# A change to a kernel

A Trainium2 kernel in raw Bass. Each change is traced through the code before it is run; then its result is given, and at the end why.

## The inputs

From the reference program:

~~~python
D_MODEL = 1024
BATCH = 1
SEQ = 512
DEPTH = 2
MEM_LEN = 256
N_MIXERS = 3
HEAD_DIM = 64
N_MIX_HEADS = 12
MIX_WIDTH = N_MIX_HEADS * HEAD_DIM
N_MEM_HEADS = 4
MEM_WIDTH = N_MEM_HEADS * HEAD_DIM
OUT_WIDTH = MIX_WIDTH + MEM_WIDTH
Q_BLOCK = 128
MLA_Q_RANK = 256
MLA_KV_RANK = 128
MLA_NOPE_DIM = 64
MLA_ROPE_DIM = 32
MLA_QK_DIM = MLA_NOPE_DIM + MLA_ROPE_DIM
MLA_V_DIM = 64
ROPE_THETA = 10000.0
MOBA_BLOCK = 256
MOBA_TOPK = 3
D_FF = 2816
CONV_WIDTH = 3
EPS = 1e-6
POS_OFFSET_MAX = 1024
FOX_IN = 3 * MIX_WIDTH + N_MIX_HEADS + MEM_WIDTH
MLA_IN = MLA_Q_RANK + MLA_KV_RANK + MLA_ROPE_DIM + MEM_WIDTH
MOBA_IN = 3 * MIX_WIDTH + MEM_WIDTH
DEPTH_2 = 1
ATTN_WIDTH = D_MODEL // 2
N_Q_HEADS = ATTN_WIDTH // HEAD_DIM
N_KV_HEADS = N_Q_HEADS // 4
Q_PER_KV = N_Q_HEADS // N_KV_HEADS
WINDOW = 128
BLOCK = 128
CONV_CH = D_MODEL // 4
CONV_WIDTH_2 = 31
MEM_WIDTH_2 = D_MODEL // 4
N_MEM_HEADS_2 = MEM_WIDTH_2 // HEAD_DIM
MIX_WIDTH_2 = ATTN_WIDTH + CONV_CH + MEM_WIDTH_2
def setup_inputs(seed=0):
    out = dict(first_inputs(seed))
    for name, value in second_inputs(seed + 1).items():
        if name != "x":
            out[name + "_2"] = value
    return out
def setup_inputs(seed=0):
    import zlib
    import numpy as np
    out = dict(_drawn_inputs(seed))
    spreads = {}
    factors = {'mem_norm': 8.0,
     'mem_q_gain': 8.0,
     'mem_k_gain': 8.0,
     'fox_q_gain': 4.802,
     'fox_k_gain': 4.248,
     'mla_qa_norm': 8.0,
     'mla_kva_norm': 5.012,
     'mla_q_gain': 8.0,
     'mla_k_gain': 8.0,
     'ffn_conv_b': 5.217,
     'g_ffn1_2': 3.58,
     'g_mix_2': 3.976,
     'g_q_2': 8.0,
     'g_k_2': 8.0,
     'sinks_2': 200.0,
     'b_dw_2': 33.816,
     'g_conv_ln_2': 30.685,
     'b_conv_ln_2': 64.0,
     'g_mem_2': 8.0,
     'g_mq_2': 8.0,
     'g_mk_2': 8.0,
     'g_ffn2_2': 3.858}
    for name, (base, spread) in spreads.items():
        noise = np.random.default_rng([zlib.crc32(name.encode()), seed]).standard_normal(out[name].shape)
        drawn = base * np.exp(spread * noise) if base else spread * noise
        out[name] = jnp.asarray(drawn.astype(out[name].dtype))
    for name, factor in factors.items():
        out[name] = (out[name] * factor).astype(out[name].dtype)
    return out
~~~

## The kernel

This version passes the check below. Parts that the changes do not touch are left out, as marked.

~~~python
from contextlib import ExitStack
import numpy as np
from concourse import mybir
F32 = mybir.dt.float32
F32R = mybir.dt.float32r
BF16 = mybir.dt.bfloat16
I32 = mybir.dt.int32
ALU = mybir.AluOpType
ACT = mybir.ActivationFunctionType
AX = mybir.AxisListType.X
T = 512
MEM = 256
D = 1024
KC = D // 128
# ... lines 15 to 18 left out
NEG = -1.0e30
# ... lines 20 to 24 left out
PI = float(np.pi)
C1 = 6.28125
C2 = float(np.float32(int((2 * np.pi - C1) * 2 ** 20) / 2 ** 20))
C3 = float(2 * np.pi - C1 - C2)
# ... lines 29 to 42 left out
def weight_plan():
    t = []
    def out(name, layer, col, rows=8, row0=0):
        for k in range(rows):
            t.append((name, layer, row0 + 128 * k, col))
# ... lines 48 to 121 left out
    at, n = {}, 0
    for name, k in PARAMS:
        at[name] = n
# ... lines 125 to 141 left out
def size_of(x, cols=1):
    n = 1
    for k in x.shape[cols:]:
# ... lines 145 to 148 left out
class Trial:
    def __init__(self, name):
        self.name, self.parts, self.array = name, [Part("", 0, None)], None
# ... lines 152 to 156 left out
    def wait_ge(self, sem, value):
        self.parts[-1].waits_for(sem, value)
    def then_inc(self, sem, n):
        self.parts[-1].raises(sem, n)
        return self
# ... lines 162 to 169 left out
    def matmul(self, out, a, b, start, stop):
        rows, cols, n = a.shape[0], size_of(a), size_of(b)
        form = (rows > 64, cols > 64)
        t = self.shaped(form)
        if b.dtype == F32:
            own = 2 * max(0.109, n / 1200)
        else:
            own = max(n / 2400 + 0.013, 0.109 if b.dtype == F32R else 0.057)
        return self.took(t + (own / 2 if rows == 64 or out.shape[0] == 64 else own))
# ... lines 179 to 208 left out
    def dma_start(self, out, a):
        return self.took(max(0.47, size_of(out) / 586))
# ... lines 211 to 214 left out
LANDING = {"pe": 0.23, "dve": 0.17, "act": 0.19, "pool": 0.2, "sp": 2.0}
class Arranged:
    def __init__(self, trials, free, reach, chains):
# ... lines 218 to 220 left out
        for e, t in trials.items():
            t.parts = t.parts[:1] + [p for p in t.parts[1:] if p.does()]
            for i, p in enumerate(t.parts):
# ... lines 224 to 227 left out
        for x, (e, i, f) in enumerate(self.node):
# ... lines 229 to 231 left out
        self.after = [[] for _ in self.node]
        self.due = [[] for _ in self.node]
        for x, (e, i, f) in enumerate(self.node):
# ... lines 235 to 240 left out
        for e, t in trials.items():
            prev = {}
            for i, p in enumerate(t.parts):
# ... lines 244 to 248 left out
            if e in free:
                behind, now = [], []
                for i, p in enumerate(t.parts):
# ... lines 252 to 257 left out
        for x, d in enumerate(self.due):
# ... lines 259 to 266 left out
    def rank(self):
        left = [len(d) for d in self.due]
        order, open_ = [], [x for x, n in enumerate(left) if not n]
# ... lines 270 to 280 left out
    def run(self):
# ... lines 282 to 285 left out
        at, form = {e: None for e in engines}, {e: None for e in engines}
# ... lines 287 to 304 left out
        while any(todo.values()) or any(x is not None for x in at.values()):
            best = None
            for e in engines:
# ... lines 308 to 316 left out
                for n, i in enumerate(todo[e][:reach]):
# ... lines 318 to 363 left out
    def wait_ge(self, sem, value):
        if self.seen.get(sem, 0) < value:
            self.seen[sem] = value
            self.eng.wait_ge(sem, value)
# ... lines 368 to 375 left out
        self.n, self.at, self.of, self.before, self.need = n, -1, {}, {}, need
# ... lines 377 to 385 left out
        self.of[key], self.before[key] = slot, free
# ... lines 387 to 418 left out
    "pcopyb": ("pcopy.act",),
    "pvals": ("pvals.pe",),
    "psink": ("psink.act",),
    "precip": ("precip.dve",),
    "pwide": ("pwide.pool",),
    "pbcast": ("pbcast.pe",),
    "pspread": ("pspread.act",),
    "pmul": ("pmix.mul", "pmix.act"),
    "pmix": ("pmix.dve",),
    "memload": (),
    "project": ("project.dve",),
    "conv": ("conv.act", "conv.dve"),
    "gsilu": ("gated.silu",),
    "gmul": ("gated.mul",),
    "gated": ("gated.act", "gated.dve"),
    "silu": ("silu.act",),
    "down": ("down.dve",),
    "store": (),
    "angles": ("angles.dve",),
    "sines": ("sines.act",),
    "rtab": ("rtab.pool",),
    "krope": ("krope.pool",),
    "trope": ("trope.pool",),
    "qrope": ("qrope.dve",),
    "zero": ("zero.pool",),
    "glu_a": ("glu_a.act",),
    "glu_b": ("glu_b.dve",),
    "tap": ("tap.dve",),
    "centre": ("centre.pe", "centre.dve"),
    "lnsquare": ("lnsquare.act",),
    "spreadout": ("spreadout.pe",),
    "lnroot": ("lnroot.act",),
    "lnscale": ("lnscale.dve",),
    "lnlog": ("lnlog.act",),
    "lnsig": ("lnsig.dve", "lnsig.act"),
    "lnmul": ("lnmul.dve", "lnmul.act"),
    "lnlow": ("lnlow.dve",),
    "tables": (),
}
def program(nc, io):
    with ExitStack() as ctx:
        def sb(name, shape, dt=F32):
            return ctx.enter_context(nc.sbuf_tensor(name, shape, dt))
        def sem(name):
            return ctx.enter_context(nc.semaphore(name))
        PA, NPAR = param_plan()
        plan = weight_plan()
        n_units = (len(plan) + UT - 1) // UT
        home, prior = slot_plan(plan)
        unit_slice = [slice(0, unit_cols(plan, u)) for u in range(n_units)]
        CB = sb("CB", [128, 384], BF16)
        IDB, MCAUS, MPREV = (CB[:, 128 * i:128 * i + 128] for i in range(3))
        EPSC = sb("EPSC", [128, 2])
# ... lines 472 to 478 stand in the diff
        RAW = [sb(f"RAW{i}", [128, 128 * UT]) for i in range(NRAW)]
        WH = [sb(f"WH{i}", [128, 128 * UT], F32R) for i in range(NSPL)]
        WL = [sb(f"WL{i}", [128, 128 * UT], F32R) for i in range(NSPL)]
        CONST = sb("CONST", [128, 140], F32R)
        ONE = sb("ONE", [128, 2])
        IDENT, IDENTR, ONES2 = CONST[:, 0:128].bitcast(F32), CONST[:, 0:128], ONE[:, :]
        SEL = CONST[:, 128:140]
        ONES = ONE[:, 0:1].broadcast_to([128, 128])
        KRT = sb("KRT", [128, 4, 32])
        KS = sb("KS", [128, 4])
        POSI = sb("POSI", [128, 2, 4], I32)
        LATR = sb("LATR", [128, 4, 8])
        QR = sb("QR", [128, 5, 16])
        sb("FILL", [128, 512 - 16 - 136 - 128 - 16 - 32 - 80])
        ACC = sb("ACC", [128, T])
        early = ExitStack()
        MT = early.enter_context(nc.sbuf_tensor("MT", [128, 8, MEM], F32))
        early.close()
        early = ExitStack()
        MLA_ROT = [early.enter_context(nc.sbuf_tensor(f"MLA_ROT{i}", [128, 16, 32], F32)) for i in range(2)]
        early.close()
        HW = T + 30
        HX = [sb(f"HX{i}", [128, HW]) for i in range(2)]
        Q_ROT = [sb(f"Q_ROT{i}", [128, 16, 16]) for i in range(2)]
        K_ROT = [sb(f"K_ROT{i}", [128, 8, 16]) for i in range(2)]
        KRO = sb("KRO", [128, 4, 32])
        sb("FILL2", [128, 60])
        KMH, KML = (sb(n, [128, 2, 2, MEM], F32R) for n in ("KMH", "KML"))
        VMEM = sb("VMEM", [128, 2, 2, MEM])
        WH.append(KMH[:, 1, :, :].rearrange("p a b -> p (a b)"))
        WL.append(KML[:, 1, :, :].rearrange("p a b -> p (a b)"))
        RS = [sb(f"RS{i}", [128, T]) for i in range(2)]
        SQ = [sb(f"SQ{i}", [128, T]) for i in range(2)]
        TMP = [sb(f"TMP{i}", [128, T]) for i in range(3)]
        mixer, own = ExitStack(), ExitStack()
        def mb(name, shape, dt=F32, stack=mixer):
            return stack.enter_context(nc.sbuf_tensor(name, shape, dt))
        def wide_pair(name, shape):
            return tuple(mb(name + x, shape, F32R, own) for x in "HL")
        AOH, AOL = (mb(n, [128, KC, T], F32R) for n in ("AOH", "AOL"))
        PP = [mb(f"PP{i}", [128, T]) for i in range(4)]
        PT = [mb(f"PT{i}", [128, T]) for i in range(2)]
        tops = []
        YB = [mb(f"YB{i}", [128, 4, 256], F32, own) for i in range(2)]
        QP = [tuple(mb(f"{n}{i}", [128, T], F32R, own) for n in ("FQH", "FQL", "FKH", "FKL")) for i in range(2)]
        VP = [mb(f"VP{i}", [128, 4, 256], F32, own) for i in range(2)]
        CUM = mb("CUM", [128, T], F32R, own)
        for i in range(2):
            WH.append(mb(f"FWH{i}", [128, 128 * UT], F32R, own))
            WL.append(mb(f"FWL{i}", [128, 128 * UT], F32R, own))
        tops.append(nc.sbuf_base)
        own.close()
        own = ExitStack()
# ... lines 532 to 535 left out
        tops.append(nc.sbuf_base)
# ... lines 537 to 543 left out
        tops.append(nc.sbuf_base)
# ... lines 545 to 551 left out
        REST = sb("REST", [128, (max(tops) - nc.sbuf_base) // 4])
        PAR = sb("PAR", [128, NPAR])
        PSTAT = [sb(f"PSTAT{i}", [128, 2, 4, 4]) for i in range(2)]
        GATE = [sb(f"GATE{i}", [128, 4, 12]) for i in range(2)]
        PSA = ctx.enter_context(nc.psum_tensor("PSA", [128, 8, T], F32))
        PS = [PSA[:, i, :] for i in range(8)]
# ... lines 558 to 560 left out
        lo, hi = slice(0, 64), slice(64, 128)
        def par(name, i=0, rows=slice(0, 128), n=1):
# ... lines 563 to 566 left out
        s_mix, s_par, s_parb, s_const, s_cb, s_tri = (sem(n) for n in ("s_mix", "s_par", "s_parb", "s_const", "s_cb", "s_tri"))
# ... lines 568 to 671 left out
        class Group:
            def __init__(self, name, layer, col, rhs, freed, N=T, row0=0, ks=None):
                self.name, self.layer, self.col, self.rhs, self.N, self.row0 = name, layer, col, rhs, N, row0
# ... lines 675 to 679 left out
            def tile(self):
                n, k = tiles_at[0], self.ks[self.at]
                assert plan[n] == (self.name, self.layer, self.row0 + 128 * k, self.col), (plan[n], self.name, k)
# ... lines 683 to 706 left out
        class Wide:
# ... lines 708 to 714 left out
            def put(self, halves=1):
                width, n0, K = len(self.cols), tiles_at[0], len(self.parts)
                nt, share = len(self.outs) // halves, len(self.outs) // len(self.banks)
                for half in range(halves):
                    tokens = range(nt * half, nt * half + nt)
                    for k in range(K):
# ... lines 721 to 723 left out
                        final = half == halves - 1
                        if half == 0:
                            for x, c in enumerate(self.cols):
# ... lines 727 to 732 left out
                        step("wide", self.g, n=n, part=self.parts[k], outs=[(t, self.outs[t]) for t in tokens],
                             start=k == 0, stop=k == K - 1, raises=ends or k == K - 1,
                             banks=self.banks[half * len(self.banks) // halves:(half + 1) * len(self.banks) // halves],
                             share=share)
                        if k == K - 1 and not final:
                            done.mark("half", self.g, "dense")
# ... lines 739 to 746 left out
                        beat(nt * self.outs[0].shape[1] / T)
                        if k == K - 1:
                            yield half
        class Walk:
# ... lines 751 to 755 left out
            def put(self):
                u0, K = tiles_at[0] // UT, len(self.parts)
                for n, tokens in enumerate(self.passes):
# ... lines 759 to 762 left out
                    for k in range(K):
                        u = u0 + k
                        if not n:
                            for x, c in enumerate(self.cols):
# ... lines 767 to 784 left out
        def dense(name, layer, col, rhs, freed, N=T, row0=0):
            d = Group(name, layer, col, rhs, lambda g: freed, N, row0)
# ... lines 787 to 842 left out
        class Pair:
            def __init__(self, q, k, v, tiles, chunk, got, cum=None, sink=None, lag=3, wants=0, limit=T):
# ... lines 845 to 848 left out
                for i, (k0, nk, masks) in enumerate(tiles):
# ... lines 850 to 854 left out
            def scaled_by(self, R, col, got):
                self.roots = (R.rearrange("p (i h) -> p h i", h=4)[:, col:col + 2, :], got)
# ... lines 857 to 867 left out
        class Unit:
            def __init__(self, subs, banks, shared):
# ... lines 870 to 874 left out
                self.rows = slice(subs[0][0], subs[-1][0] + 1)
            def of(self, bufs, at, x):
                return bufs[at[0]][:, 256 * x:256 * x + self.width] if self.shared else bufs[at[x]][:, 0:self.width]
            def scores(self, xs, cols):
                a, b = self.banks
                if xs == slice(0, 2):
                    return PSA[:, a:b + 1, cols]
                return PS[self.banks[xs.start]][:, cols]
            def tops(self, xs, S):
                if self.even:
                    src = self.scores(xs, slice(0, self.width))
                    if len(self.subs) > 1:
                        form = "p h (i k) -> p h i k" if xs == slice(0, 2) else "p (i k) -> p i k"
                        src = src.rearrange(form, i=len(self.subs))
                    rows = self.rows if len(self.subs) > 1 else self.rows.start
                    return [(S[:, xs, 0, rows] if xs == slice(0, 2) else S[:, xs.start, 0, self.rows], src)]
                return [(S[:, xs, 0, i], self.scores(xs, slice(col, col + nk))) for i, col, k0, nk, masks in self.subs]
        class Pairs:
# ... lines 893 to 904 left out
            def score(self, n, u):
                job, key, jkey = self.jobs[n], (self.id, n, u), (self.id, n)
                if u == 0:
                    pstats.take(jkey, [("pwide.pool", jkey)])
                self.at[key] = t = Unit(job.units[u], pick_pair(att_ring), job.spare)
                held.update(t.banks)
                for x, b in enumerate(t.banks):
                    psum.take(("pscore", key, x), [("pexp.act", key + (x,))], b)
                step("pscore", key, job=job, u=u, t=t)
                S, tokens = PSTAT[pstats.of[jkey]], pstats.before[jkey]
                def rest():
                    need(job.roots[1] if job.roots else [])
                    for xs in ((slice(0, 2),) if t.joint else (slice(0, 1), slice(1, 2))):
                        step("pmax", key + (xs.start,), job=job, t=t, xs=xs, S=S, tile=key, before=tokens)
                    if job.sealed(u) and job.sink is not None:
                        step("psink", jkey, job=job, S=S, last=key + (0 if t.joint else 1,))
                    after(0.8 if job.spare else 0, exponents)
                def exponents():
# ... lines 923 to 926 left out
                    for x in range(2):
                        step("pexp", key + (x,), job=job, t=t, x=x, S=S, P=t.of(PP, t.P, x), before=tokens, src=PS[t.banks[x]],
# ... lines 929 to 931 left out
            def turn(self, n, u):
                job, key = self.jobs[n], (self.id, n, u)
# ... lines 934 to 936 left out
                for n_, b in enumerate(t.banks[0:t.parts]):
# ... lines 938 to 942 left out
                def copies():
                    if job.sealed(u):
# ... lines 945 to 956 left out
                after(0.5 if job.spare else 0.6, copies)
                return 0.25 * t.width / 128
            def values(self, n, u):
                job, key, jkey, ckey = self.jobs[n], (self.id, n, u), (self.id, n), (self.id, self.jobs[n].chunk)
# ... lines 961 to 964 left out
                step("pvals", key, job=job, u=u, jkey=jkey, t=t, PT=self.PT)
# ... lines 966 to 977 left out
            def recip(self, n):
                job, jkey = self.jobs[n], (self.id, n)
                S = PSTAT[pstats.of[jkey]]
                step("precip", jkey, job=job, S=S, last=self.end(n))
                i = tmp.take(("inv", jkey), [("pbcast.pe", jkey)])
                step("pwide", jkey, S=S, inv=TMP[i], before=tmp.before["inv", jkey])
            def mix(self, n):
                job, key = self.jobs[n], (self.id, self.jobs[n].chunk)
                free = self.free(job.chunk)
                need(free)
                F, h, l = TMP[tmp.of["pmix", key]], AOH[:, job.chunk, :], AOL[:, job.chunk, :]
# ... lines 989 to 997 left out
            def run_by_twos(self, first):
                rounds = [(n, us) for n, job in enumerate(self.jobs[0:first])
                          for us in [range(len(job.units))[i:i + 2] for i in range(0, len(job.units), 2)]]
# ... lines 1001 to 1037 left out
        CAUSAL = [(0, 128 * (i + 1), [(128 * i, MCAUS)]) for i in range(4)]
# ... lines 1039 to 1050 left out
        def projection(name, layer, order, first, late, rhs, norm, att):
# ... lines 1052 to 1073 left out
            for n, c in enumerate(range(3, KC)):
# ... lines 1075 to 1128 left out
        def mem_parts(c):
            s = slice(MEM * (c % 2), MEM * (c % 2) + MEM)
            return AOH[:, 2 + c // 2, s], AOL[:, 2 + c // 2, s]
        def mem_parts_late(c):
            s = slice(MEM * (c % 2), MEM * (c % 2) + MEM)
# ... lines 1134 to 1136 left out
        def wide(norm, name, cols, outs, banks, copies, use, freed=lambda g: [], take=lambda g: (None, []), halves=1, lag=3):
# ... lines 1138 to 1142 left out
            def evac(h):
# ... lines 1144 to 1149 left out
                step("evac", (g, h), copies=c[h * n:h * n + n], before=before,
                     got=[("totalc.act", norm.name), ("half" if h < halves - 1 else "dense", g)])
# ... lines 1152 to 1155 left out
        def walk(norm, name, cols, width, banks, passes, copies, use, take, lag=3):
# ... lines 1157 to 1171 left out
        def up(name, p, parts, copies, take, each):
# ... lines 1173 to 1176 left out
            for k in range(len(parts)):
                for x, c in enumerate(cols):
# ... lines 1179 to 1209 left out
        def by_heads(Y, nt, tables=None):
            y = [Y[:, 2 * h:2 * h + 2, :].rearrange("p t (x d) -> p (t x) d", d=64) for h in range(nt // 2)]
            cols = [slice(8 * h, 8 * h + 8) for h in range(nt // 2)]
# ... lines 1213 to 1221 left out
        def squares(g, F, h, got):
# ... lines 1223 to 1225 left out
            step("ssq", (g, h), src=src, Q=Q.rearrange("p (a b) -> p a b", a=src.shape[1]), before=sq.before["ssq", g, h],
# ... lines 1227 to 1253 left out
        def heads(g, F, got, dsts, h0=0, h1=None, lags=(2, 2, 3.5, 4, 2.5), S=None):
            h1, end = (len(F.squares), True) if h1 is None else (h1, h1 == len(F.squares))
            part = slice(h0, h1 if h1 < len(F.squares) else None)
# ... lines 1257 to 1286 left out
        def turn(g, x, got, dst, lag=1):
            ins, h, l, gain, free = dst
            rows, n = ins[0].shape[-1], 128 * len(ins)
# ... lines 1290 to 1297 left out
        def mem_kv(m, mem, banks, take):
# ... lines 1299 to 1303 left out
            wide(mem, name, (0, 128, 256, 384), [PS[b][:, :] for b in banks], banks,
                 lambda Y: [(Y[:, t, :], PS[b][:, 0:256], RX[:, 1 + m, t:t + 1]) for t, b in enumerate(banks)]
                 + [(VMEM[:, m, t, :], PS[b][:, 256:512], RX[:, 1 + m, t:t + 1]) for t, b in enumerate(banks)],
# ... lines 1307 to 1402 left out
        def lat_use(g, Y, h):
            step("krope", 0, got=("evac.act", (g, 0)))
            Yt = Y.rearrange("p (t x) d -> p t (x d)", t=4)
            for x, gain in enumerate((par("qa", 0), par("qa", 1), par("kva"))):
                after(3 + 0.6 * x, lambda x=x, gain=gain: turn(g, x, ("evac.act", (g, 0)), (
                    chunks_of(Yt, 4, x), AOH[:, 3 + x, :], AOL[:, 3 + x, :], gain, lambda: []), 0.6))
            F = Form([(Yt[:, 0:2, 0:256], 2, 256, slice(0, 2)), (Yt[:, 2:4, 0:256], 2, 256, slice(2, 4)),
                      (Yt[:, :, 256:384], 4, 128, slice(4, 8))],
                     [(slice(0, 8), [(slice(0, 4), 256, None), (slice(4, 8), 128, None)])], [])
# ... lines 1412 to 1450 left out
        def turn_pair(gq, gk, yq, yk_, p, ends):
            w, free = places[p % 2], [("dense", (g_mem[1], g_mq)[p])] if p < 2 else [att.last(2 + p - 2, "pscore.pe")]
            def go(x):
                j, key = 2 * (p % 2) + x // 2, x % 2
                Y, g = (yk_, gk) if key else (yq, gq)
                turn(g, j, ends[key], ([Y[:, 4 * t + j, :] for t in range(4)], w[2 * x], w[2 * x + 1],
                                       par("mlak", 0, slice(0, 96)) if key else None, lambda: free), 0.8)
# ... lines 1458 to 1460 left out
        for gr in range(3):
            until(lat[0][2] + lat[1][2], 1)
            def queries(g, Y, t, gr=gr):
                F = Form([(Y[:, 4 * x:4 * x + 4, :], 4, 96, slice(4 * x, 4 * x + 4)) for x in range(4)],
                         [(slice(0, 16), [(slice(0, 16), 96, None)])],
# ... lines 1466 to 1478 left out
            def keys(g, Y, t, gr=gr):
                k = [Y[:, 8 * x:8 * x + 8, 0:64] for x in range(2)]
                R = lambda S: S[:, 3, :].rearrange("p (t h) -> p t h", h=4).unsqueeze(3).broadcast_to([128, 4, 4, 32])
                F = Form([(k[x], 8, 64, slice(8 * x, 8 * x + 8)) for x in range(2)],
                         [(slice(0, 16), [(slice(0, 16), 96, KS)])],
# ... lines 1484 to 1493 left out
            def finish_heads(g, F, lag, out=None, gr=gr):
# ... lines 1495 to 1501 left out
                def scale():
                    for h, (dst, src, R) in enumerate(F.scales):
# ... lines 1504 to 1599 left out
        def kv_use(g, Y, h):
            if h:
                y = Y.rearrange("p t c -> p (t c)")[:, 0:512].rearrange("p (a d) -> p a d", d=64)
                M = [RT[:, 128 * x:128 * x + 128].rearrange("p (a b) -> p a b", b=16) for x in range(2)]
                F = Form([(y, 8, 64, slice(0, 8))], [(slice(0, 8), [(slice(0, 8), 64, None)])],
# ... lines 1605 to 1614 left out
        tiles = [(0, 128, [(0, MCAUS)])] + [(128 * (i - 1), 256, [(0, MPREV), (128, MCAUS)]) for i in range(1, 4)]
# ... lines 1616 to 1618 left out
        roots_of = {what: dense_at[0] + n for n, what in enumerate(BLK_GROUPS)}
        for n, j in enumerate(jobs):
# ... lines 1621 to 1623 left out
        for c, j in enumerate(jobs[4:]):
# ... lines 1625 to 1669 left out
        def tensor(pe):
            w = pe if trial(pe) else Once(pe)
            for s in turns(pe, "pe"):
                k, key, a = s.kind, s.key, s.a
                if k == "dense":
# ... lines 1675 to 1677 left out
                    out, n_k = PS[a["bank"]][:, 0:a["N"]], len(a["tiles"])
                    for c, (n, xh, xl, got) in enumerate(a["tiles"]):
# ... lines 1680 to 1690 left out
                elif k == "wide":
# ... lines 1692 to 1700 left out
                    for t, out in a["outs"]:
                        c = slice(128 * t, 128 * t + 128)
                        wh, wl = (x[home[u]][:, 128 * j:128 * j + out.shape[1]] for x in (WH, WL))
# ... lines 1704 to 1707 left out
                        p.then_inc(done.sem("dense"), 1)
                elif k == "up":
                    out, c = a["out"], slice(128 * a["t"], 128 * a["t"] + 128)
                    for t in psum.before[("up",) + key]:
                        w.wait_ge(*done(*t))
                    for n, (h, l, got) in enumerate(a["parts"]):
                        u = a["n"] // UT + n
                        for t in got:
                            w.wait_ge(*done(*t))
                        w.wait_ge(*done("split.dve", u))
                        wh, wl = (x[home[u]][:, 0:out.shape[1]] for x in (WH, WL))
                        pe.matmul(out, h[:, c], wh, start=(n == 0), stop=False)
                        pe.matmul(out, l[:, c], wh, start=False, stop=False)
                        p = pe.matmul(out, h[:, c], wl, start=False, stop=(n == len(a["parts"]) - 1))
                    p.then_inc(done.sem("dense"), 1)
                elif k == "total":
                    nm = a["norm"]
                    w.wait_ge(s_one, 1)
                    for t in psum.before["total", key]:
                        w.wait_ge(*done(*t))
                    w.wait_ge(*done(*nm.fed(nm.adds[-1])))
                    pe.matmul(PS[a["bank"]][:, 0:nm.N], ONES, nm.acc, start=True, stop=True).then_inc(done.sem("total.pe"), 1)
                elif k == "totalc":
                    nm = a["norm"]
                    w.wait_ge(s_one, 1)
                    for t in psum.before["totalc", key]:
                        w.wait_ge(*done(*t))
                    w.wait_ge(*done(*nm.fed(nm.adds[-1])))
                    for t in range(nm.N // 128):
                        p = pe.matmul(PS[a["bank"]][:, 2 * t:2 * t + 2], nm.acc[:, 128 * t:128 * t + 128], ONES2,
                                      start=True, stop=True)
                    p.then_inc(done.sem("totalc.pe"), 1)
                elif k == "qturn":
                    for t in psum.before["qturn", key]:
                        w.wait_ge(*done(*t))
                    w.wait_ge(*done(*a["got"]))
                    w.wait_ge(s_ident, 1)
                    for t, y in enumerate(a["ins"]):
                        p = pe.transpose(PS[a["bank"]][0:y.shape[-1], 128 * t:128 * t + 128], y, IDENT)
                    p.then_inc(done.sem("qturn.pe"), 1)
                elif k == "cum":
                    for t in psum.before["cum"]:
                        w.wait_ge(*done(*t))
                    w.wait_ge(s_tri, 16)
                    w.wait_ge(*done("gate.dve", 0))
                    for x in range(4):
                        for i in range(x + 1):
                            p = pe.matmul(PS[a["bank"]][0:12, 128 * x:128 * x + 128], GATE[0][:, i, :],
                                          TRI if i == x else ONES, start=(i == 0), stop=(i == x))
                    p.then_inc(done.sem("cum.pe"), 1)
                elif k == "pscore":
                    job, tile = a["job"], a["t"]
                    for x in range(2):
# ... lines 1761 to 1767 stand in the diff
                            w.wait_ge(*done("cum.dve", 0))
# ... lines 1769 to 1774 stand in the diff
                                              stop=not leads and m == len(marks) - 1)
                        return p
                    if leads:
                        mark()
                    if job.cum is not None:
                        for m, (i, col, k0, nk, masks) in enumerate(tile.subs):
                            for x in range(2):
                                r, h = slice(64 * x, 64 * x + 64), job.cum[x]
                                pe.matmul(PS[tile.banks[x]][:, col:col + nk], SEL[r, h:h + 1].broadcast_to([64, 128]),
                                          CUM[r, k0:k0 + nk], start=(m == 0 and not leads), stop=False)
                    opens = not leads and job.cum is None
                    for n, (qx, kx) in enumerate(((0, 0), (0, 1), (1, 0))):
                        for m, (i, col, k0, nk, masks) in enumerate(tile.subs):
                            qs, ks = slice(128 * i, 128 * i + 128), slice(k0, k0 + nk)
                            for x in range(2):
                                p = pe.matmul(PS[tile.banks[x]][:, col:col + nk], job.q[x][qx][:, qs], job.k[x][kx][:, ks],
                                              start=(opens and n == 0 and m == 0),
                                              stop=((leads or not marks) and n == 2 and m == len(tile.subs) - 1))
                    if marks and not leads:
                        p = mark()
                    p.then_inc(done.sem("pscore.pe"), 1)
                elif k == "pturn":
                    for t in a["before"]:
                        w.wait_ge(*done(*t))
                    w.wait_ge(*done("pexp.act", key))
                    for x in range(a["t"].width // 128):
                        c = slice(128 * x, 128 * x + 128)
                        p = pe.transpose(a["out"][:, c], a["P"][:, c], IDENT)
                    p.then_inc(done.sem("pturn.pe"), 1)
                elif k == "pvals":
                    job, tile = a["job"], a["t"]
                    if a["u"] == 0:
                        for t in psum.before["pvals", a["jkey"]]:
                            w.wait_ge(*done(*t))
                    for t in tile.copied:
                        w.wait_ge(*done(*t))
                    for i, col, k0, nk, masks in tile.subs:
                        nb = nk // 128
                        for j in range(nb):
                            for x in range(2):
                                r = slice(64 * x, 64 * x + 64)
                                p = pe.matmul(PS[6][r, 128 * i:128 * i + 128], job.v[:, k0 // 128 + j, r],
                                              tile.of(a["PT"], tile.PT, x)[:, col + 128 * j:col + 128 * j + 128], start=(j == 0),
                                              stop=(j == nb - 1))
                    p.then_inc(done.sem("pvals.pe"), 1)
                elif k == "pbcast":
                    for t in psum.before["pbcast", key]:
                        w.wait_ge(*done(*t))
                    w.wait_ge(*done("pwide.pool", key))
                    for i in range(4):
                        c = slice(128 * i, 128 * i + 128)
                        p = pe.transpose(PS[a["bank"]][:, c], a["inv"][:, c], IDENT)
                    p.then_inc(done.sem("pbcast.pe"), 1)
# ... lines 1828 to 1841 left out
        def vector(dve):
# ... lines 1843 to 1846 left out
            for s in turns(dve, "dve"):
# ... lines 1848 to 1906 left out
                elif k == "qrope":
                    A, B, M, y = a["A"], a["B"], a["M"], a["y"]
                    n, d = A.shape[1], A.shape[2] // 2
# ... lines 1910 to 1913 left out
                    for m, (x, tab) in enumerate(((y[:, :, 0:d], A), (y[:, :, d:2 * d], B))):
# ... lines 1915 to 1958 left out
                elif k == "pmax":
# ... lines 1960 to 1962 left out
                    job, tile, xs = a["job"], a["t"], a["xs"]
                    tops = tile.tops(xs, a["S"])
                    for n, (top, src) in enumerate(tops):
                        m = dve.tensor_reduce(top, src, AX, ALU.max, negate=True)
                        if job.roots:
                            m.then_inc(v_in.sem, v_in.up())
                    if job.roots:
                        root, got = job.roots
# ... lines 1971 to 1975 left out
                        if job.sink is not None:
# ... lines 1977 to 1979 left out
                            h = job.sink[0]
# ... lines 1981 to 1988 left out
                elif k == "precip":
# ... lines 1990 to 1992 left out
                    if a["job"].sink is not None:
# ... lines 1994 to 2011 left out
                    dve.tensor_tensor(x, PS[a["bank"]][:, :], x, ALU.add).then_inc(done.sem("project.dve"), 1)
# ... lines 2013 to 2041 left out
                    stt(x, PS[a["bank"]][:, :], a["weight"], x, ALU.mult, ALU.add).then_inc(done.sem("down.dve"), 1)
                elif k == "angles":
# ... lines 2044 to 2047 left out
                    if key == 0:
# ... lines 2049 to 2054 left out
                        for m, f in ((0, slice(0, 16)), (1, slice(16, 24))):
# ... lines 2056 to 2086 left out
                    dve.tensor_tensor(HX[key][:, 30:30 + T], PS[a["bank"]][:, :], SG[key],
                                      ALU.mult).then_inc(done.sem("glu_b.dve"), 1)
# ... lines 2089 to 2128 left out
        def scalar(act):
# ... lines 2130 to 2132 left out
            for s in turns(act, "act"):
# ... lines 2134 to 2204 left out
                elif k == "pexp":
                    St, x, roots = a["S"], a["x"], a["job"].roots
# ... lines 2207 to 2209 left out
                    for i, col, k0, nk, masks in a["t"].subs:
                        z = act.activation(a["P"][:, col:col + nk], a["src"][:, col:col + nk], ACT.Exp, bias=St[:, x, 0, i:i + 1],
# ... lines 2212 to 2223 left out
                elif k == "psink":
                    St = a["S"]
                    w.wait_ge(*done("pmax.dve", a["last"]))
                    for x in range(2):
                        z = act.activation(St[:, x, 2, :], St[:, x, 0, :], ACT.Exp, bias=par("sink", a["job"].sink[x]))
# ... lines 2229 to 2234 left out
                elif k == "conv":
# ... lines 2236 to 2239 left out
                    act.activation(CV[cv.of[key]][:, :], PS[a["bank"]][:, :], ACT.Identity,
                                   bias=par(f"cb{a['layer']}", a["idx"]),
# ... lines 2242 to 2264 left out
                    act.activation(SG[key], PS[a["bank"]][:, :], ACT.Sigmoid).then_inc(done.sem("glu_a.act"), 1)
# ... lines 2266 to 2298 left out
        def gpsimd(pool):
# ... lines 2300 to 2319 left out
            def turned(y, A, B, M, out):
                n, d = A.shape[1], A.shape[2] // 2
                M4 = [m.rearrange("p a (b c) -> p a b c", b=2) for m in M]
                for m, (x, tab) in enumerate(((y[:, :, 0:d], A), (y[:, :, d:2 * d], B))):
# ... lines 2324 to 2327 left out
            for s in turns(pool, "pool"):
                k, key, a = s.kind, s.key, s.a
                if k == "rtab":
# ... lines 2331 to 2334 left out
                    for t in a["before"]:
                        w.wait_ge(*done(*t))
                    pool.tensor_scalar(NS, CS[:, 1, :, :], -1.0, None, ALU.mult).then_inc(g_in.sem, g_in.up())
                    w.wait_ge(g_in.sem, g_in.n)
                    for x, parts in enumerate(((CS[:, 0], CS[:, 1]), (NS, CS[:, 0]))):
                        for y, part in enumerate(parts):
                            out = MLA_ROT[x][:, :, 16 * y:16 * y + 16].rearrange("p (t h) f -> p t h f", t=4)
                            pool.tensor_copy(out, part[:, :, 0:16].unsqueeze(2).broadcast_to(
                                [128, 4, 4, 16])).then_inc(g_in.sem, g_in.up())
                            for q, (tab, nh) in enumerate(((Q_ROT, 4), (K_ROT, 2))):
                                out = tab[x][:, :, 8 * y:8 * y + 8].rearrange("p (t h) f -> p t h f", t=4)
                                gain = par("gr", 16 * q + 8 * x, n=8)
                                for h in range(nh):
                                    z = pool.tensor_tensor(out[:, :, h, :], part[:, :, 16:24],
                                                           gain.unsqueeze(1).broadcast_to([128, 4, 8]), ALU.mult)
                                    if (x, y, q, h) == (1, 1, 1, 1):
                                        z.then_inc(done.sem("rtab.pool"), 1)
                                    else:
                                        z.then_inc(g_in.sem, g_in.up())
                elif k == "krope":
                    w.wait_ge(*done("rtab.pool", 0))
                    w.wait_ge(*done(*a["got"]))
                    A, B = (x[:, :, :].rearrange("p (t h) f -> p t h f", t=4)[:, :, 0, :] for x in MLA_ROT)
                    M = [RS[x][:, 0:128].rearrange("p (t f) -> p t f", t=4) for x in range(2)]
                    turned(KRT[:, :, :], A, B, M, KRO[:, :, :]).then_inc(done.sem("krope.pool"), 1)
                    w.wait_ge(*done("krope.pool", 0))
                elif k == "trope":
                    w.wait_ge(*done("rtab.pool", 0))
                    for t in a["got"]:
                        w.wait_ge(*done(*t))
                    w.wait_ge(g_in.sem, g_in.n)
                    turned(a["y"], a["A"], a["B"], a["M"], a["y"]).then_inc(done.sem("trope.pool"), 1)
                    w.wait_ge(*done("trope.pool", key))
                elif k == "pwide":
                    for t in a["before"]:
                        w.wait_ge(*done(*t))
                    w.wait_ge(*done("precip.dve", key))
                    pool.tensor_copy(a["inv"][:, :].rearrange("p (i x d) -> p i x d", i=4, x=2),
                                     a["S"][:, :, 3, :].rearrange("p x i -> p i x").unsqueeze(3).broadcast_to(
                                         [128, 4, 2, 64])).then_inc(done.sem("pwide.pool"), 1)
                elif k == "zero":
                    pool.memset(HX[key][:, 0:30], 0.0).then_inc(done.sem("zero.pool"), 1)
        def sync(sp):
            w = sp if trial(sp) else Once(sp)
            gain, first = slice(PA["mix0"], PA["mix0"] + KC), PA["dw"]
            for c in range(KC):
                sp.dma_start(XT[:, c, :], io["x"][:, c, :]).then_inc(s_x[c], 16)
                if c == 0:
                    sp.dma_start(PAR[:, gain], io["par"][:, gain]).then_inc(s_mix, 16)
                if c >= NRAW:
                    w.wait_ge(*done("split.act", c - NRAW))
                    w.wait_ge(*done("split.dve", c - NRAW))
                sp.dma_start(RAW[c % NRAW][:, unit_slice[c]], io["w"][c][:, unit_slice[c]]).then_inc(s_raw[c % NRAW], 16)
# ... lines 2388 to 2394 stand in the diff
                k, key, a = s.kind, s.key, s.a
                if k == "split" and KC <= key + NRAW < n_units:
                    u = key + NRAW
                    w.wait_ge(*done("split.act", key))
                    w.wait_ge(*done("split.dve", key))
                    sp.dma_start(RAW[u % NRAW][:, unit_slice[u]], io["w"][u][:, unit_slice[u]]).then_inc(s_raw[u % NRAW], 16)
                    if key == 10:
                        sp.dma_start(MT[:, :, :], io["mem"][0]).then_inc(s_mem[0], 16)
                elif k == "memload":
                    w.wait_ge(*done("part.act", ("mem0", KC - 1)))
                    w.wait_ge(*done("part.dve", ("mem0", KC - 1)))
                    w.wait_ge(*done("square.act", ("mem0", KC - 1)))
                    sp.dma_start(MT[:, :, :], io["mem"][1]).then_inc(s_mem[1], 16)
                elif k == "store":
                    w.wait_ge(*done(*a["got"]))
                    sp.dma_start(io["out"][:, key, :], XT[:, key, :]).then_inc(s_out, 16)
            sp.wait_ge(s_out, 16 * KC)
        trials = {}
        for name, run in (("pe", tensor), ("dve", vector), ("act", scalar), ("pool", gpsimd), ("sp", sync)):
            trials[name] = Trial(name)
            run(trials[name])
        for count in (v_in, a_in, g_in):
            count.n = 0
        def chains(e, p):
            return [ORDERED.get(p.kind, p.kind)]
        arranged.append(Arranged(trials, ("dve", "act", "pe"), {"pe": 6, "dve": 16, "act": 16, "pool": 1}, chains))
        block = ctx.enter_context(nc.Block())
        block.tensor(tensor)
        block.vector(vector)
        block.scalar(scalar)
        block.gpsimd(gpsimd)
        block.sync(sync)
def lay_out(x):
    f = {k: np.asarray(v) for k, v in x.items()}
    fox = f["fox_w_in"][0]
    pad = np.zeros((D, 116), fox.dtype)
    mla = f["mla_w_in"][0]
    kr = mla[:, 384:416]
    w2 = f["w_in_2"][0]
    o2 = f["w_out_2"][0]
    q2 = w2[:, 0:512].reshape(D, 2, 4, 64).transpose(0, 2, 1, 3).reshape(D, 512)
    src = {
        "w_mem_kv": f["w_mem_kv"], "w_mem_kv_2": f["w_mem_kv_2"][0],
        "fox": np.concatenate([fox[:, 2304:2316], pad, fox[:, :2304], fox[:, 2316:]], 1),
        "mla": np.concatenate([mla[:, 416:], kr, kr, kr, kr, mla[:, :384]], 1),
        "mla_q": f["mla_w_q_up"][0], "mla_kv": f["mla_w_kv_up"][0],
        "w_out_2": np.concatenate([o2[0:512].reshape(2, 4, 64, D).transpose(1, 0, 2, 3).reshape(512, D), o2[512:]]),
        "w_in_2": np.concatenate([w2[:, 1024:1280], w2[:, 768:1024], q2, w2[:, 512:768], w2[:, 1280:]], 1),
    }
    def tile(key):
        if key is None:
            return 0.0
        name, layer, r, c = key
        a = src[name] if name in src else f[name][layer]
        return a[r:r + 128, c:c + 128]
    plan = weight_plan()
    n = (len(plan) + UT - 1) // UT
    w = np.zeros((n, 128, 128 * UT), np.float32)
    for i, key in enumerate(plan):
        w[i // UT, :, 128 * (i % UT):128 * (i % UT) + 128] = tile(key)
    def cols(a):
        return a.reshape(-1, 128).T
    def twice(a):
        return np.concatenate([a, a]).reshape(128, 1)
    def rows(a):
        return np.concatenate([a, np.zeros(128 - a.size, a.dtype)]).reshape(128, 1)
    fr0 = (10000.0 ** (-np.arange(0, 32, 2) / 32)).astype(np.float32)
    fr1 = (500000.0 ** (-np.arange(8) / 8)).astype(np.float32)
    def past_rope(g):
        return twice(np.concatenate([np.ones(16, g.dtype), g[16:]]))
    gq2, gk2 = f["g_q_2"][0], f["g_k_2"][0]
    p = {
        "mix0": cols(f["norm_mix"][0]), "mix1": cols(f["norm_mix"][1]), "nf0": cols(f["norm_ffn"][0]),
        "nf1": cols(f["norm_ffn"][1]), "memn": cols(f["mem_norm"]), "f1": cols(f["g_ffn1_2"][0]),
        "mix2": cols(f["g_mix_2"][0]), "memn2": cols(f["g_mem_2"][0]), "f2": cols(f["g_ffn2_2"][0]),
        "mq0": twice(f["mem_q_gain"][0]), "mq1": twice(f["mem_q_gain"][1]), "foxq": twice(f["fox_q_gain"][0]),
        "gq2": past_rope(gq2), "gmq2": twice(f["g_mq_2"][0]), "mlaq": rows(f["mla_q_gain"][0]),
        "mk0": twice(f["mem_k_gain"][0]), "mk1": twice(f["mem_k_gain"][1]), "foxk": twice(f["fox_k_gain"][0]),
        "gk2": past_rope(gk2), "gmk2": twice(f["g_mk_2"][0]), "mlak": rows(f["mla_k_gain"][0]),
        "qa": cols(f["mla_qa_norm"][0]), "kva": cols(f["mla_kva_norm"][0]), "bf": np.broadcast_to(f["fox_b_f"][0], (128, 12)),
        "db": cols(f["b_dw_2"][0]), "lg": cols(f["g_conv_ln_2"][0]), "lb": cols(f["b_conv_ln_2"][0]),
        "dw": f["w_dw_2"][0].reshape(31, 2, 128).transpose(2, 1, 0).reshape(128, 62),
        "sink": np.broadcast_to(f["sinks_2"][0], (128, 8)),
        "fr": np.broadcast_to(np.concatenate([fr0, fr1]), (128, 24)),
        "gr": np.broadcast_to(np.concatenate([gq2[:16], gk2[:16]]), (128, 32)),
    }
    for i in range(2):
        p[f"cw{i}"] = f["ffn_conv_w"][i].reshape(3, 44, 128).transpose(2, 1, 0).reshape(128, 132)
        p[f"cb{i}"] = cols(f["ffn_conv_b"][i])
    parts = [p[name] for name, _ in PARAMS]
    def chunks(a):
        return a.T.reshape(8, 128, -1).transpose(1, 0, 2)
    eye = np.eye(128, dtype=np.float32)
    sel = np.zeros((128, 12))
    for j in range(12):
# ... lines 2490 to 2496 stand in the diff
        "tri": (q <= k).astype(np.float32),
        "pos": np.stack([f[k][0].reshape(4, 128).T for k in ("positions", "positions_2")], 1),
    }
def kernel(**inputs):
    import concourse.bacc as bacc
    from concourse.bass_utils import run_bass_kernel_spmd as run
    nc = bacc.Bacc("TRN2", target_bir_lowering=False, num_devices=1)
    laid = {k: np.ascontiguousarray(v) for k, v in lay_out(inputs).items()}
    io = {k: nc.dram_tensor(f"in_{k}", v.shape, mybir.dt.from_np(v.dtype), kind="ExternalInput").ap()
          for k, v in laid.items()}
    io["out"] = nc.dram_tensor("out_x", (128, KC, T), F32, kind="ExternalOutput").ap()
    program(nc, io)
    r = run(nc, [{f"in_{k}": v for k, v in laid.items()}], core_ids=[0])
    got = r.results[0]["out_x"]
    return np.ascontiguousarray(got.transpose(1, 0, 2).reshape(D, T).T)[None]
~~~

## The check

Each version is built for the chip and then run in the instruction-level simulator with its race detector on. The run must end, and the outputs must be finite and agree with the reference within bounds. A version can fail by a data race, a semaphore race, a deadlock, NaN or inf, wrong values, a read of memory that it has not written, or a refusal by the build. The simulator fills memory that was never written with NaN and refuses most reads of bytes that still belong to an earlier tile.

## Change 1, to the kernel above

~~~diff
--- before.py
+++ after.py
@@ -472,7 +472,8 @@
         NSINK = sb("NSINK", [128, 8])
         RX = sb("RX", [128, 3, 4])
         SS = [sb(f"SS{i}", [128, 4, 16]) for i in range(2)]
-        EDGE = sb("EDGE", [128, -nc.sbuf_base % 2048 // 4])
+        CBS = sb("CBS", [128, 256], BF16)
+        IDBS, MCAUSS = CBS[:, 0:128], CBS[:, 128:256]
         XT = sb("XT", [128, KC, T])
         HNh = sb("HNh", [128, KC, T], F32R)
         HNl = sb("HNl", [128, KC, T], F32R)
@@ -1761,7 +1762,7 @@
                         for t in psum.before["pscore", key, x]:
                             w.wait_ge(*done(*t))
                     if a["u"] == 0:
-                        w.wait_ge(s_cb, 16)
+                        w.wait_ge(s_cb, 32)
                         for t in job.got:
                             w.wait_ge(*done(*t))
                         if job.cum is not None:
@@ -1769,6 +1770,14 @@
                     marks = [(col + c, mask) for i, col, k0, nk, masks in tile.subs for c, mask in masks]
                     leads = 128 * len(marks) == tile.width and job.q[0][0].shape[0] == 64
                     def mark():
+                        if job.q[0][0].shape[0] == 64 and not leads:
+                            for m, (col, mask) in enumerate(marks):
+                                for n, (ident, tri) in enumerate(((IDB, MCAUS), (IDBS, MCAUSS))):
+                                    for x in range(2):
+                                        r = slice(64 * x, 64 * x + 64)
+                                        p = pe.matmul(PS[tile.banks[x]][:, col:col + 128], ident[r, :], tri[r, :],
+                                                      start=False, stop=n == 1 and m == len(marks) - 1)
+                            return p
                         for m, (col, mask) in enumerate(marks):
                             for x in range(2):
                                 p = pe.matmul(PS[tile.banks[x]][:, col:col + 128], IDB, mask, start=leads and m == 0,
@@ -2388,7 +2397,8 @@
             sp.dma_start(PAR[:, gain.stop:first], io["par"][:, gain.stop:first]).then_inc(s_par, 16)
             sp.dma_start(PT[1][:, 0:140], io["const"]).then_inc(s_const, 16)
             sp.dma_start(TRI, io["tri"]).then_inc(s_tri, 16)
-            sp.dma_start(CB[:, :], io["cb"]).then_inc(s_cb, 16)
+            sp.dma_start(CB[:, :], io["cb"][:, 0:384]).then_inc(s_cb, 16)
+            sp.dma_start(CBS[:, :], io["cb"][:, 384:640]).then_inc(s_cb, 16)
             sp.dma_start(PAR[:, first:], io["par"][:, first:]).then_inc(s_parb, 16)
             sp.dma_start(POSI[:, :, :], io["pos"]).then_inc(s_pos, 16)
             for s in turns(sp, "sp"):
@@ -2490,7 +2500,8 @@
         sel[[j, 32 + j, 64 + j, 96 + j], j] = 1.0
     const = np.concatenate([eye, sel], 1).astype(np.float32)
     q, k = np.arange(128)[:, None], np.arange(128)[None, :]
-    cb = np.concatenate([eye, np.where(k <= q, 0.0, NEG), np.where(k > q, 0.0, NEG)], 1).astype(mybir.dt.np(BF16))
+    cb = np.concatenate([eye, np.where(k <= q, 0.0, NEG), np.where(k > q, 0.0, NEG)], 1)
+    cb = np.concatenate([cb, np.roll(cb[:, 0:256], 64, 0)], 1).astype(mybir.dt.np(BF16))
     return {
         "w": w, "par": np.concatenate(parts, 1), "const": const, "cb": cb,
         "x": chunks(f["x"][0]), "mem": np.stack([chunks(f["mem"][0]), chunks(f["mem_2"][0])]),
~~~

### Trace

1. The diff, hunk by hunk.
- Hunk 1 drops the pad `EDGE` and allocates `CBS` [128, 256] bf16 in SBUF, with views `IDBS` (columns 0:128) and `MCAUSS` (128:256).
- Hunk 2 raises the TensorE wait in `pscore` from `s_cb` 16 to 32.
- Hunk 3 adds a branch to `mark()` for 64-row queries with `not leads`: four 64-row matmuls per mark into `PS[tile.banks[x]][:, col:col + 128]`, reading `IDB`, `MCAUS`, `IDBS`, `MCAUSS`.
- Hunk 4 splits the `cb` load into two DMAs, `CB` from columns 0:384 and `CBS` from 384:640, both adding 16 to `s_cb`.
- Hunk 5 widens the host array `cb` to 640 columns with `np.roll(cb[:, 0:256], 64, 0)`.

2. Allocation. `CBS` costs 256 × 2 = 512 bytes per partition. Before `EDGE` stood CB 768, EPSC 8, NSINK 32, RX 48 and two SS of 256, together 1368 bytes before any alignment. `EDGE` padded `nc.sbuf_base` to a multiple of 2048. From a 2048-aligned start the pad was at most 680 bytes, so the total shrinks by up to 168 bytes; otherwise growth is at most 512. The start address is not printed, so the total cannot be formed. `XT` and everything after it may move off the 2048 boundary but stay on multiples of 4 bytes, and the Trainium skill, page "SBUF — State Buffer", asks only that an operand start at a multiple of its element size. All later tensors, including the aliased ones in the `early` and `own` stacks, are allocated after this point and shift by the same amount, so their overlaps relative to each other are kept.

3. Host data. The roll is along axis 0, so row p of the new block is row (p − 64) mod 128 of the old one, which equals row (p + 64) mod 128. Then `IDBS[p, q]` is 1 where q = (p + 64) mod 128, and `MCAUSS[p, :]` is `MCAUS[(p + 64) mod 128, :]`. The widths agree: 384 + 256 = 640, and both DMA slices match their tiles, [128, 384] and [128, 256]. The cast to bf16 comes after the concatenation, so neither DMA casts and both are legal on the sync queue.

4. The semaphore `s_cb`. Two DMAs are now in flight on one semaphore. Can a wait be met by a mix of their increments? The printed wait is `w.wait_ge(s_cb, 32)`, the full total, which is reached only when both transfers have landed. A remaining wait for 16 elsewhere would be ambiguous. `IDB`, `MCAUS` and `MPREV` appear in the printed code only as matmul operands inside `pscore`, and the printed `qturn`, `pturn` and `pbcast` steps use `IDENT` under `s_ident`. Parts of `vector`, `scalar` and the head of `gpsimd` are left out. On the printed lines, 32 is the only value awaited.

5. Who writes `CBS` before its first read? Only `sp.dma_start(CBS[:, :], io["cb"][:, 384:640])`, which fills all 128 × 256 elements. The wait sits under `if a["u"] == 0`, and it precedes that job's matmuls on the TensorE queue. Later units follow a unit 0 in the code, and `Once.wait_ge` only drops repeats of a value already awaited. `CBS` is allocated on `ctx` and shares bytes with nothing. Both DMAs are issued unconditionally before the `turns(sp, "sp")` loop, ahead of which the sync queue waits only on `split.act` and `split.dve`, so 32 is reached and no cycle arises.

6. Values of the new branch. A matmul gives out[q, k] = sum over p of ident[p, q] × tri[p, k].
- x = 0, n = 0: rows 0:64 of `IDB` and `MCAUS`. Output rows 0..63 get `MCAUS[q, :]`, rows 64..127 get 0.
- x = 0, n = 1: `IDBS[p, p + 64]` = 1 for p in 0..63, with `MCAUSS[p]` = `MCAUS[p + 64]`. Rows 64..127 get their mask rows.
- x = 1, n = 0: rows 64:128 of `IDB` and `MCAUS` give output rows 64..127 their masks.
- x = 1, n = 1: `IDBS[p, p − 64]` = 1 for p in 64..127, with `MCAUSS[p]` = `MCAUS[p − 64]`, which covers rows 0..63.
Each bank therefore receives the whole of `MCAUS` once. A check: q = 70, k = 100 in bank 0 takes p = 6 at n = 1, `MCAUS[70, 100]` = NEG, correct since 100 > 70. The products 0 × NEG are finite zeros, so no NaN appears.

7. The branch ignores `mask` and always adds `MCAUS`. Can a tile with `MPREV` reach it? `MPREV` occurs only in `tiles`: (0, 128, one mask), then three tiles of width 256 with two masks each. Every 128 columns there carry a mask, so `128 * len(marks) == tile.width` holds for any packing: 128 = 128, 256 = 256, and 3 marks for 128 + 256 = 384. With 64-row queries `leads` is then true and the old path runs; with other row counts the first condition fails and the old path runs too. The lines that form `Unit.width` are left out; the old path's use of `leads` to open the bank implies it is the summed width. The `CAUSAL` tiles of width 128, 256, 384 and 512 have one mark each, at columns 0, 128, 256 and 384 of the tile, always `MCAUS`; the first two are packed into one unit of width 384 with two marks, and with 64-row queries all four take the branch. Jobs without marks never call it, because of `if marks and not leads`.

8. Accumulation flags. All new matmuls have `start=False`. With `not leads`, the bank is opened by the `cum` matmul (`start=(m == 0 and not leads)`) or by `opens and n == 0 and m == 0`. The score matmuls then write all 128 partitions over `col:col + nk`, which contains the marked block, for example 384:512 in the last tile. The Trainium skill, page "PSUM — Partial Sum Buffer", states that a matmul without the first flag adds where the written bit is set, so the masks add onto the scores. `stop` is set at n = 1 of the last mark for both x, once per bank. The returned `p` is the last matmul, and that page states matmuls complete in program order, so `pscore.pe` still covers them all.

9. Row tiles and banks. That page warns that two TensorE writes from different row tiles of one tiling mode into one bank and quadrant collide. In the new branch x = 0 uses partitions 0:64 and `banks[0]`, x = 1 uses 64:128 and `banks[1]`, for both n; the roll exists to keep that. The preceding `cum` matmuls use the same pairing, `r = slice(64 * x, 64 * x + 64)` with `tile.banks[x]`. The score matmuls use `job.q[x]` with 64 rows; its construction is left out, and the printed `lo, hi` slices and `job.v[..., r]` fit the same halves. `ident[r, :]` and `tri[r, :]` start at the same partition, 0 or 64, both bf16, shape [64, 128], output [128, 128] fp32 within one bank: a legal matmul.

10. The schedule model. `Trial.matmul` reads `a.shape[0]` = 64 and prices the new calls, so `Arranged` may order steps differently. The printed waits are keyed through `done(...)` and `psum.before`, not through timing, and no wait is removed by the diff.

11. Weighing. No fault follows from the printed lines. The riskiest new access is the 64-row read of `CBS` accumulated into the score banks; it is closed by `w.wait_ge(s_cb, 32)` for the data and by the shared `x` in `r` and `tile.banks[x]` for the bank. Residual risks, in order: `job.q[x]` sitting on other partitions than `r`, an unprinted wait on `s_cb`, and a layout effect of losing `EDGE`. The forecast is a pass.

Verdict before the run: it passes the check (chance of passing: 82 in 100).

### Result

The version passed the check. It also gave the right result on a Trainium2 chip.

## Why change 1 passed

A near version failed with a data race:

~~~text
PsumBankConflict: PSUM bank conflict (core 0): PE WRITE(PSA) and the earlier PE WRITE(PSA) both use PSUM bank 2, partitions 0-31, and nothing orders them: the earlier instruction is PE instruction #603 and engine PE is only synchronized with PE instructions through #552. PSUM collision: two Tensor Engine matmuls from different row tiles (stationary operands at SBUF partitions 0 and 64, tiling mode 64x128) write the same PSUM bank quadrant (partitions 0-127 and 0-127) without ordering. The PE array runs different row tiles of one tiling mode concurrently; on trn2 this is NRT error 1004 (PSUM_COLLISION) at 4 or more fp32 columns per matmul and silently wrong sums at 1-2 columns.
[cut]
~~~

From that version to this one:

~~~diff
--- before.py
+++ after.py
@@ -473,5 +473,6 @@
         RX = sb("RX", [128, 3, 4])
         SS = [sb(f"SS{i}", [128, 4, 16]) for i in range(2)]
-        EDGE = sb("EDGE", [128, -nc.sbuf_base % 2048 // 4])
+        CBS = sb("CBS", [128, 256], BF16)
+        IDBS, MCAUSS = CBS[:, 0:128], CBS[:, 128:256]
         XT = sb("XT", [128, KC, T])
         HNh = sb("HNh", [128, KC, T], F32R)
@@ -1762,5 +1763,5 @@
                             w.wait_ge(*done(*t))
                     if a["u"] == 0:
-                        w.wait_ge(s_cb, 16)
+                        w.wait_ge(s_cb, 32)
                         for t in job.got:
                             w.wait_ge(*done(*t))
@@ -1772,9 +1773,9 @@
                         if job.q[0][0].shape[0] == 64 and not leads:
                             for m, (col, mask) in enumerate(marks):
-                                for half in range(2):
+                                for n, (ident, tri) in enumerate(((IDB, MCAUS), (IDBS, MCAUSS))):
                                     for x in range(2):
-                                        r = slice(64 * (x ^ half), 64 * (x ^ half) + 64)
-                                        p = pe.matmul(PS[tile.banks[x]][:, col:col + 128], IDB[r, :], mask[r, :],
-                                                      start=False, stop=half == 1 and m == len(marks) - 1)
+                                        r = slice(64 * x, 64 * x + 64)
+                                        p = pe.matmul(PS[tile.banks[x]][:, col:col + 128], ident[r, :], tri[r, :],
+                                                      start=False, stop=n == 1 and m == len(marks) - 1)
                             return p
                         for m, (col, mask) in enumerate(marks):
@@ -2397,5 +2398,6 @@
             sp.dma_start(PT[1][:, 0:140], io["const"]).then_inc(s_const, 16)
             sp.dma_start(TRI, io["tri"]).then_inc(s_tri, 16)
-            sp.dma_start(CB[:, :], io["cb"]).then_inc(s_cb, 16)
+            sp.dma_start(CB[:, :], io["cb"][:, 0:384]).then_inc(s_cb, 16)
+            sp.dma_start(CBS[:, :], io["cb"][:, 384:640]).then_inc(s_cb, 16)
             sp.dma_start(PAR[:, first:], io["par"][:, first:]).then_inc(s_parb, 16)
             sp.dma_start(POSI[:, :, :], io["pos"]).then_inc(s_pos, 16)
@@ -2499,5 +2501,6 @@
     const = np.concatenate([eye, sel], 1).astype(np.float32)
     q, k = np.arange(128)[:, None], np.arange(128)[None, :]
-    cb = np.concatenate([eye, np.where(k <= q, 0.0, NEG), np.where(k > q, 0.0, NEG)], 1).astype(mybir.dt.np(BF16))
+    cb = np.concatenate([eye, np.where(k <= q, 0.0, NEG), np.where(k > q, 0.0, NEG)], 1)
+    cb = np.concatenate([cb, np.roll(cb[:, 0:256], 64, 0)], 1).astype(mybir.dt.np(BF16))
     return {
         "w": w, "par": np.concatenate(parts, 1), "const": const, "cb": cb,
~~~

The exposed place is the four 64-row mask matmuls per mark into `PS[tile.banks[x]]`. The deciding rule stands in the Trainium skill, page "PSUM — Partial Sum Buffer": TensorE writes from different row tiles of one tiling mode into one bank and quadrant collide, and program order does not separate them. The message states the same rule.

The near version used `r = slice(64 * (x ^ half), 64 * (x ^ half) + 64)`. For `banks[0]` that is stationary rows 0:64 at `half` 0 and rows 64:128 at `half` 1, with no wait between them. This fits the message: "stationary operands at SBUF partitions 0 and 64, tiling mode 64x128", both writing partitions 0-127 of bank 2. Of the pair the message numbers only the earlier write, #603, so the pair is likely a `half` 1 mask matmul and an earlier 64-row write to that bank.

This version has `r = slice(64 * x, 64 * x + 64)` for both n, so each bank stays with one row tile, as in the `cum` matmuls. The missing half comes from `np.roll(cb[:, 0:256], 64, 0)`: in rows 0:64, `IDBS` selects output rows 64..127 and `MCAUSS` holds their masks. `w.wait_ge(s_cb, 32)` is the sum of both DMAs, 16 + 16, so `CBS` has landed before it is read. The chip run gave the right result.

The trace in hindsight. Step 9 decided it, by tying `r` and `tile.banks[x]` to the same x; steps 4 and 6 closed the wait and the values. Step 4 is false in one detail that does not touch the verdict: of the printed steps only `qturn` waits on `s_ident`, while `pturn` and `pbcast` use `IDENT` with no printed wait on it. 

Steps 4, 7 and 9 rested on left-out lines: other waits on `s_cb`, `Unit.width`, and the partitions of `job.q[x]`. Step 9 supported the last only with `lo, hi` and `job.v`, which do not fix it. Step 2 could not form the space total.

The pass settles, for this build and these inputs, that the layout fits without `EDGE`, that no ambiguous wait on `s_cb` was reported, that no `MPREV` tile got a wrong mask, and that the score and mask matmuls raised no bank conflict.

To carry over. When a 128-row matmul is split into 64-row matmuls, list for each PSUM bank and quadrant the start partitions of the stationary operands of one tiling mode that write it with no wait or explicit drain between them; each bank and quadrant must see only one. When a second DMA joins a semaphore and both can be in flight together, check that the waits on it move to the full total.
